# A change to a kernel

A Trainium2 kernel in Tile. Each change is traced through the code before it is run; then its result is given, and at the end why.

## The inputs

From the reference program:

~~~python
D_MODEL = 1024
BATCH = 1
SEQ = 512
DEPTH = 2
DEC_BATCH = 1
DEC_SEQ = 64
PAST_LEN = 512
CHUNK = 64
Q_BLOCK = 128
SB_HEADS = 4
SB_HD = 64
SB_W = SB_HEADS * SB_HD
GLA_HEADS = 4
GLA_DK = 32
GLA_DV = 64
GLA_QK_W = GLA_HEADS * GLA_DK
GLA_W = GLA_HEADS * GLA_DV
GLA_GATE_RANK = 16
GLA_TAU = 16.0
GLA_BLOCK = 16
MLA_HEADS = 8
MLA_Q_LORA = 256
MLA_KV_LORA = 128
MLA_NOPE = 64
MLA_ROPE = 32
MLA_V = 64
MLA_W = MLA_HEADS * MLA_V
ROPE_THETA = 10000.0
MIX_W = SB_W + GLA_W + MLA_W
N_IN = 3 * SB_W + 2 * GLA_QK_W + 2 * GLA_W + GLA_GATE_RANK + MLA_Q_LORA + MLA_KV_LORA + MLA_ROPE
MEM_LEN = 256
MEM_HEADS = 4
MEM_HD = 128
MEM_W = MEM_HEADS * MEM_HD
D_FF = -(-8 * D_MODEL // (3 * 256)) * 256
NORM_EPS = 1e-6
kernel_name = 'hybrid_sb_gla_mla_stream_step'
~~~

The reference program's inputs, by name, type and shape:

~~~text
x_prompt: float32 [1, 512, 1024]
x_sample: float32 [1, 64, 1024]
mem_prompt: float32 [1, 256, 1024]
cache_sb_k: float32 [2, 1, 512, 4, 64]
cache_sb_v: float32 [2, 1, 512, 4, 64]
state_gla: float32 [2, 1, 4, 32, 64]
cache_mla_latent: float32 [2, 1, 512, 128]
cache_mla_krope: float32 [2, 1, 512, 32]
cache_mem_k: float32 [2, 1, 256, 4, 128]
cache_mem_v: float32 [2, 1, 256, 4, 128]
g_mix_norm: float32 [2, 1024]
w_in: float32 [2, 1024, 1968]
w_gla_gate: float32 [2, 16, 128]
b_gla_gate: float32 [2, 128]
g_gla_out: float32 [2, 64]
g_sb_out: float32 [2, 64]
g_cq: float32 [2, 256]
w_uq: float32 [2, 256, 768]
g_qn: float32 [2, 64]
g_qr: float32 [2, 32]
g_kr: float32 [2, 32]
g_ckv: float32 [2, 128]
w_ukv: float32 [2, 128, 1024]
g_kn: float32 [2, 64]
g_mla_out: float32 [2, 64]
w_out: float32 [2, 1024, 1024]
g_cross_norm: float32 [2, 1024]
g_mem_norm: float32 [2, 1024]
w_cq: float32 [2, 1024, 512]
w_ck: float32 [2, 1024, 512]
w_cv: float32 [2, 1024, 512]
g_cqn: float32 [2, 128]
g_ckn: float32 [2, 128]
w_co: float32 [2, 512, 1024]
g_ffn_norm: float32 [2, 1024]
w_gate: float32 [2, 1024, 2816]
w_up: float32 [2, 1024, 2816]
w_down: float32 [2, 2816, 1024]
~~~

## The kernel

This version passes the check below. Parts that the changes do not touch are left out, as marked.

~~~python
from contextlib import ExitStack
import numpy as np
import concourse.bass as bass
import concourse.tile as tile
from concourse import mybir
from concourse.masks import make_identity
from concourse._compat import with_exitstack
F32 = mybir.dt.float32
F32R = mybir.dt.float32r
U32 = mybir.dt.uint32
AF = mybir.ActivationFunctionType
ALU = mybir.AluOpType
AX = mybir.AxisListType
DEPTH = 2
SLACK = 0.1
LAT = 0.35
# ... lines 17 to 19 left out
T = NP + NS
PAST = 512
HF = T // 2
KD = D // 128
D_FF = 2816
MEM = 256
EPS = 1e-6
TILES = [(0, 128), (128, 128), (256, 128), (384, 128), (512, 64)]
BIGN = 2304
MLA_SCALE = 96 ** -0.5
# ... lines 30 to 35 stand in the diff
        self.pe, self.last = 0.0, 0.0
        self.tiles, self.rings = {}, {}
    def tile(self, ap, tag, bufs):
        ring = self.rings.setdefault(tag, {"bufs": bufs, "held": []})
        self.record(ap).update(ring=ring, free=None)
        return ap
    def record(self, ap):
        t = ap.tensor
        r = self.tiles.get(t.name)
        if r is None:
            n = int(np.prod(t.shape[1:]))
            r = self.tiles[t.name] = {"w": np.zeros((4, n)), "r": np.zeros((4, n)), "last": 0.0, "kept": False,
                                      "ring": None, "free": 0.0, "eng": None}
        return r
    def room(self, tag):
        ring = self.rings.get(tag)
        if ring is None or len(ring["held"]) < ring["bufs"]:
            return 0.0
        return min((h["last"] for h in ring["held"] if not h["kept"]), default=1e9)
    def keep(self, ap):
        self.record(ap)["kept"] = True
    def view(self, a, ap):
        dims = list(ap.ap)
        ps, pn = dims[0]
# ... lines 60 to 65 left out
        return np.lib.stride_tricks.as_strided(a[:, lo:], [a.shape[0]] + [n for _, n in dims[1:]],
                                               [s[0]] + [abs(st) * s[1] for st, _ in dims[1:]])
    def bank(self, ap):
        return ap.space == bass.MemoryType.PSUM
    def cost(self, eng, op, aps, kw):
# ... lines 71 to 84 left out
        if kw.get("op") == ALU.pow:
# ... lines 86 to 89 left out
    def place(self, eng, ready, c):
# ... lines 91 to 93 left out
        i = next(i for i, (a, b) in enumerate(gaps) if max(a, ready) + c <= b)
        a, b = gaps[i]
        start = max(a, ready)
        gaps[i:i + 1] = [g for g in ([a, start], [start + c, b]) if g[1] - g[0] > 0.05]
        return start
    def note(self, eng, op, args, kw, result):
# ... lines 100 to 105 left out
        ready = 0.0
        for a in ins:
            if chip(a):
                r = self.record(a)
                w = r["w"] if self.bank(a) else self.view(r["w"], a)
                ready = max(ready, w.max() + (0.0 if r["eng"] == eng else LAT))
        for a in outs:
# ... lines 113 to 115 left out
            if r["free"] is None:
                ring = r["ring"]
                r["free"] = 0.0
                if len(ring["held"]) == ring["bufs"]:
                    old = min((h for h in ring["held"]), key=lambda h: (h["kept"], h["last"]))
                    ring["held"] = [h for h in ring["held"] if h is not old]
                    r["free"] = old["last"]
                ring["held"].append(r)
            if self.bank(a):
                ready = max(ready, r["free"] + LAT, r["r"].max() + LAT, 0.0 if eng == "pe" else r["w"].max())
            else:
                ready = max(ready, r["free"] + LAT, self.view(r["w"], a).max(), self.view(r["r"], a).max())
        if eng == "dma":
            nbytes = 4 * max(int(np.prod(a.shape)) for a in aps)
            end = ready + nbytes / 190e3 + 2.0
            if chip(outs[0]):
                end = self.last = self.place("dma", ready, nbytes / 190e3) + nbytes / 190e3 + 2.0
        else:
            c = self.cost(eng, op, aps, kw)
            if eng == "pe":
                start = max(self.pe, ready)
                self.pe = start + c
            else:
                start = self.place(eng, ready, c)
            end = start + c
            self.last = end
        for a in ins:
            if chip(a):
# ... lines 144 to 146 left out
                r["last"] = max(r["last"], end)
                if eng != "pe":
                    r["kept"] = False
        for a in outs:
            if chip(a):
# ... lines 152 to 154 left out
                r["last"] = max(r["last"], end)
# ... lines 156 to 158 left out
class Timed:
    def __init__(self, engine, name, tc, chain):
        self.engine, self.name, self.tc, self.clock, self.chain = engine, name, tc, tc.clock, chain
        self.key = name
    def __getattr__(self, op):
        fn = getattr(self.engine, op)
        def call(*args, **kw):
            r = fn(*args, **kw)
            if self.key in self.chain:
                if self.chain[self.key] is not None:
                    behind(self.tc, r.ins, self.chain[self.key])
                self.chain[self.key] = r.ins
            self.clock.note(self.name, op, args, kw, r)
            return r
        return call
class Engines:
    def __init__(self, tc):
        nc, self.chain = tc.nc, {}
        for attr, engine, name in (("tensor", nc.tensor, "pe"), ("scalar", nc.scalar, "act"), ("vector", nc.vector, "dve"),
                                   ("gpsimd", nc.gpsimd, "pool"), ("sync", nc.sync, "dma"), ("queue", nc.scalar, "dma"),
                                   ("pool_queue", nc.gpsimd, "dma")):
            setattr(self, attr, Timed(engine, name, tc, self.chain))
        self.pool_queue.key = "pool"
@with_exitstack
def tile_hybrid(ctx, tc, ins, outs):
    clock = tc.clock = Clock()
    nc = Engines(tc)
    I = ins
# ... lines 187 to 189 left out
    bp = ctx.enter_context(tc.tile_pool(name="bp", bufs=11))
    up = ctx.enter_context(tc.tile_pool(name="up", bufs=3))
    sp = ctx.enter_context(tc.tile_pool(name="sp", bufs=8))
    pp = ctx.enter_context(tc.tile_pool(name="pp", bufs=1, space=bass.MemoryType.PSUM))
    uid = [0]
    phase = ["in"]
    UB = {"u": 3, "j": 4, "kp": 3, "sg": 3, "R": 1, "oS": 2, "gate": 3}
    WB = {"wH": 3, "wL": 3}
    PB = {"D": 3, "S": 2, "T": 3}
    def nm(s):
        uid[0] += 1
        return f"{phase[0]}.{s}_{uid[0]}"
    def big(dt=F32, name="b"):
        return clock.tile(bp.tile([128, BIGN], dt, tag="big", name=nm(name)), "big", 11)
# ... lines 204 to 206 left out
    def take_turn(name):
# ... lines 208 to 210 left out
        turn["pool"] = turn["close"].enter_context(tc.tile_pool(name=name, bufs=2, reuse_waits="tile"))
    ctx.callback(lambda: turn["close"].close())
    take_turn("attn0")
    def u(tag="u", name=None):
        pool = up if tag in ("u", "R") else turn["pool"]
        return clock.tile(pool.tile([128, T], F32, tag=tag, name=nm(name or tag), bufs=UB[tag]), tag, UB[tag])
    def pt4(name="pt"):
        return clock.tile(turn["pool"].tile([128, 1024], F32, tag="pt", name=nm(name), bufs=2), "pt", 2)
    def small(n, tag="s"):
        bufs = {"s": 8, "y": 4}.get(tag, 1)
        return clock.tile(sp.tile([128, 16 if tag == "y" else 8], F32, tag=tag, name=nm(tag), bufs=bufs), tag, bufs)[:, :n]
    def small4():
        return clock.tile(sp.tile([128, 128], F32, tag="s4", name=nm("s4"), bufs=2), "s4", 2)
    def ps_(tag):
        return clock.tile(pp.tile([128, 512], F32, tag=tag, name=nm(tag), bufs=PB[tag]), tag, PB[tag])
# ... lines 226 to 230 left out
    def act(out, in_, func, **kw):
        name = TABLES.get(func)
# ... lines 233 to 241 left out
    def copyA(out, in_, scale=None):
        if scale is None:
            act(out, in_, AF.Copy)
        else:
            act(out, in_, AF.Identity, scale=scale)
# ... lines 247 to 251 left out
    def fetch_w(src, kt, n, src2=None):
# ... lines 253 to 277 left out
    for r0, g in ((16, "g_cross_norm"), (32, "g_ffn_norm"), (48, "g_mem_norm")):
# ... lines 279 to 282 left out
    for r0, g in ((72, "g_sb_out"), (74, "g_gla_out"), (76, "g_mla_out")):
# ... lines 284 to 329 left out
    def load_w(src, kt, n, src2=None, by="m"):
        return split_w(fetch_w(src, kt, n, src2), by)
    def split_w(raw, by="m", between=None):
        kt, n = raw.shape[1:]
# ... lines 334 to 352 left out
    def mm(out, l, r, first=True, last=True, more=False):
        nc.tensor.matmul(out, lhsT=l, rhs=r, start=first, stop=last, skip_group_check=more)
    def mm3(out, lH, lL, rH, rL, first, last, more=False):
# ... lines 356 to 361 left out
    def ws_steps(w, m0, kt, aH, aL, evac, halves=(0, 1), tag="D"):
        ph = phase[0]
# ... lines 364 to 384 left out
    class XNorm:
# ... lines 386 to 390 left out
        def split(self, k, cs):
            g = gT[:, self.g0 + k:self.g0 + k + 1]
            copyA(self.h(k)[:, cs], X[:, k, cs], scale=g)
            stt(self.l(k)[:, cs], X[:, k, cs], g, self.h(k)[:, cs], MUL, SUB)
        def add(self, k):
            self.split(k, slice(0, T))
            s = u()
            act(s, X[:, k, :], AF.Square)
            if k:
                tt(s, s, self.acc, ADD, None if k == KD - 1 else nc.gpsimd)
            self.acc = s
# ... lines 402 to 408 left out
        def Rn(self):
            if self.cols is None:
                self.cols = small(5, "Rn")
                pt = ps_("T")
                for t, (r0, rn) in enumerate(TILES):
# ... lines 414 to 421 left out
    class WNorm:
        def __init__(self, g0):
            self.g0, self.acc = g0, [None, None]
            self.x = [big(name="xs") for _ in range(2)]
        def add(self, k, a):
            x = X[:, k, a * HF:(a + 1) * HF]
            copyA(self.x[a][:, k * HF:(k + 1) * HF], x, scale=gT[:, self.g0 + k:self.g0 + k + 1])
            s = u()[:, 0:HF]
            act(s, x, AF.Square)
            if k:
                tt(s, s, self.acc[a], ADD)
            self.acc[a] = s
        def finish(self, a):
# ... lines 435 to 441 left out
            if a == 0:
                H, L = big(F32R, "bH"), big(F32R, "bL")
                for q, x in enumerate((b11, b21)):
# ... lines 445 to 454 left out
            self.sides.append([(P, P, 0), (Q, Q, 0)])
        def sums(self):
# ... lines 457 to 460 left out
            Ha, La, Hb, Lb = (big(F32R, "bT") for _ in range(4))
# ... lines 462 to 478 left out
    def wino_w(src):
        raw = fetch_w(src, KD, 256)
        a11, a12, a21, a22 = (raw[:, q * 4:q * 4 + 4, m * 128:(m + 1) * 128] for m in range(2) for q in range(2))
        def split(x, own):
            H, L = (clock.tile((turn["pool"] if own else wp).tile([128, 1024], F32R, tag=tag, name=nm(tag),
                                                                  bufs=2 if own else WB[tag]), tag, 2 if own else WB[tag])
                    for tag in (("sH", "sL") if own else ("wH", "wL")))
            n = x.shape[1] * 128
            H, L = (y[:, 0:n].rearrange("p (k n) -> p k n", n=128) for y in (H, L))
            split_to(x, H, L)
            return H, L
        def sums():
            return clock.tile(turn["pool"].tile([128, 1024], F32, tag="sum", name=nm("sum"), bufs=2), "sum",
                              2).rearrange("p (k n) -> p k n", n=128)
        out = {}
        A = split(raw[:, :, 0:128], False)
# ... lines 495 to 499 left out
        B = split(s, True)
# ... lines 501 to 504 left out
        C = split(z, True)
        out[7], out[3] = (C, 0), (C, 4)
        out[4] = (split(a22, False), 0)
        return out
    def winograd(w, xf, put):
        def product(d, p, more=False):
# ... lines 511 to 513 left out
        def keep(d):
            c = clock.tile(turn["pool"].tile([128, HF], F32, tag="part", name=nm("part"), bufs=4), "part", 4)
            copyA(c, d)
# ... lines 517 to 526 left out
        y = ps_("S")[:, 0:HF]
# ... lines 528 to 552 left out
    ps = ps_("T")
    nc.tensor.transpose(ps[:, 0:16], gmix, ident[0:16, 0:16])
    nc.vector.tensor_copy(gT[:, 0:16], ps[:, 0:16])
    def gains():
        ps = ps_("T")
        nc.tensor.transpose(ps[:, 0:84], grow, ident[0:84, 0:84])
        nc.vector.tensor_copy(gT[:, 16:84], ps[:, 16:84])
        stt(gT[:, 78:80], gT[:, 78:80], MLA_SCALE, gT[:, 80:82], MUL, MUL)
        nc.vector.tensor_scalar(gT[:, 70:72], gT[:, 70:72], MEM_SCALE, None, op0=MUL)
        nc.vector.memset(blk, 1.0)
        nc.gpsimd.affine_select(blk, blk, pattern=[[-16, 8]], compare_op=ALU.is_ge, fill=0.0, base=0, channel_multiplier=1)
        nc.gpsimd.affine_select(blk, blk, pattern=[[16, 8]], compare_op=ALU.is_ge, fill=0.0, base=15, channel_multiplier=-1)
        trilf = u("u", "trilf")[:, 0:128]
        nc.vector.memset(trilf, 1.0)
        nc.gpsimd.affine_select(trilf, trilf, pattern=[[1, 128]], compare_op=ALU.is_ge, fill=0.0, base=0, channel_multiplier=-1)
        nc.gpsimd.affine_select(trilf, trilf, pattern=[[-16, 8], [0, 16]], compare_op=ALU.is_ge, fill=0.0, base=0, channel_multiplier=1)
        nc.gpsimd.tensor_copy(trilm, trilf)
        return
        yield
# ... lines 572 to 577 left out
    def x_rstd(t0, t1):
        d = ps_("T")
        diags = u("u", "dg")
        for t in range(t0, t1):
# ... lines 582 to 584 left out
            mm(d[:, (t - t0) * 128:(t - t0) * 128 + n], ones_x[0:n, :], dg)
        c0, c1 = TILES[t0][0], sum(TILES[t1 - 1])
        copyA(xn0.rows[:, c0:c1], d[:, 0:c1 - c0], scale=float(D))
    for t, (c0, n) in enumerate(TILES):
        if t < 3:
            x_squares(t, n)
        for i in range(0, KD, 4):
# ... lines 592 to 597 left out
            else:
                copyA(X[:, i:i + 4, c0:c0 + n], src)
        def splits(k0, k1):
            for k in range(k0, k1):
                xn0.split(k, slice((t // 2 - 1) * HF, t // 2 * HF))
# ... lines 603 to 605 left out
            splits(4, KD)
        if t == 4:
            x_rstd(0, 3)
            splits(0, KD)
    for t in (3, 4):
        x_squares(t, TILES[t][1])
    rstd_small(ss[:, 3:5], 1.0)
    x_rstd(3, 5)
    nc.chain.clear()
# ... lines 615 to 642 stand in the diff
            ln = task["line"]
            if ln:
# ... lines 645 to 657 stand in the diff
                    x["after"] = tag[6:] if tag and tag.startswith("after ") else None
                    if tag == "d" or x["after"]:
                        x["ready"], x["tag"] = 0.0, "D"
                    else:
                        x["ready"], x["tag"] = clock.last, tag
                except StopIteration:
                    self.tasks = [y for y in self.tasks if y is not x]
                    self.end(x)
                self.start()
            assert not any(ln["units"] for ln in self.lines), "a unit waits for an event that never comes"
# ... lines 668 to 678 left out
    def memory_turn(l, out):
        H = out["H"] = big(F32R, "mH")[:, 0:KD * MEM].rearrange("p (k c) -> p k c", c=MEM)
        L = out["L"] = big(F32R, "mL")[:, 0:KD * MEM].rearrange("p (k c) -> p k c", c=MEM)
        for t in range(2):
            for i in range(0, KD, 4):
# ... lines 684 to 687 left out
                for j in range(4):
                    g = gT[:, 48 + 8 * l + i + j:49 + 8 * l + i + j]
                    cs = slice(t * 128, (t + 1) * 128)
                    copyA(H[:, i + j, cs], d[:, j * 128:(j + 1) * 128], scale=g)
                    stt(L[:, i + j, cs], d[:, j * 128:(j + 1) * 128], g, H[:, i + j, cs], MUL, SUB)
                yield "T"
    def memory_kv(l, out, od):
# ... lines 695 to 700 left out
        for which, name in ((0, "w_ck"), (1, "w_cv")):
            for c in range(2):
                w = load_w(I[name][l, :, c * 256:(c + 1) * 256], KD, 256, by="k")
                for t in range(2):
# ... lines 705 to 708 left out
                    rows = slice(t * 128, (t + 1) * 128)
# ... lines 710 to 718 left out
                    copyA(kn, ps.rearrange("p (h d) -> p h d", d=128))
# ... lines 720 to 726 left out
                    def turn(c=c, t=t, kn=kn):
# ... lines 728 to 730 left out
                        copyA(mkT[:, 2 * c:2 * c + 2, t * 128:(t + 1) * 128],
                              pt[:, 0:256].rearrange("p (h c) -> p h c", c=128))
                    od.later(turn)
# ... lines 734 to 738 left out
    def put_y(t, k0, k1):
        phase[0] = "out"
# ... lines 741 to 750 left out
        else:
            copyA(y, d[0:n, 0:(k1 - k0) * 128])
        nc.sync.dma_start((y_p[0, c0:c0 + n, :] if t < 4 else y_s[0])[:, k0 * 128:k1 * 128], y)
    def layer(l, xn):
        wi = I["w_in"][l]
        gbl = layer_gains(l)
        phase[0] = f"win{l}"
        od = Order()
        st, mem = {}, {}
        W = f"win{l}"
        oSB = [u("oS", "qo") for _ in range(2)]
        sbk = big(name="sbk")[:, 0:2176].rearrange("p (a t) -> p a t", t=1088)
        sbv = big(name="sbv").rearrange("p (t c) -> p t c", c=256)
        def nat(c0, n, fn, fn2=None, c1=None, n1=0):
            w = load_w(wi[:, c0:c0 + n], KD, n, None if c1 is None else wi[:, c1:c1 + n1], by="k")
            n += n1
            for t, (r0, rn) in enumerate(TILES):
# ... lines 768 to 772 left out
                if fn2 is not None:
                    od.later(lambda a=(t, r0, rn, x): fn2(*a))
                yield "d"
        def ka_out(t, r0, rn):
# ... lines 777 to 780 left out
            copyA(kn, pt[0:rn, 0:256])
            dst = o_kp[l, 0, r0:r0 + rn] if t < 4 else o_ks[l, 0]
            nc.sync.dma_start(dst.rearrange("p h d -> p (h d)"), kn)
        def va1(t, r0, rn, ps):
            copyA(sbv[0:rn, t, :], ps, scale=xn.Rn[0:rn, t:t + 1])
            dst = o_vp[l, 0, r0:r0 + rn] if t < 4 else o_vs[l, 0]
            nc.sync.dma_start(dst.rearrange("p h d -> p (h d)"), sbv[0:rn, t, :])
        def sb_past():
            nc.sync.dma_start(sbv[:, 5:9, :], I["cache_sb_v"][l, 0].rearrange("(t p) h d -> p t (h d)", p=128))
            pk = [u("j", "pk")[:, 0:512].rearrange("p (t c) -> p t c", c=256) for _ in range(2)]
            for t in range(0, 4, 2):
                nc.sync.dma_start(pk[t // 2],
                                  I["cache_sb_k"][l, 0, t * 128:(t + 2) * 128].rearrange("(t p) h d -> p t (h d)", p=128))
            yield "T"
            for t in range(4):
                pt = ps_("T")
                for p in range(2):
                    tr(pt[:, p * 128:(p + 1) * 128], pk[t // 2][:, t % 2, p * 128:(p + 1) * 128])
                copyA(sbk[:, :, T + t * 128:T + (t + 1) * 128], pt[:, 0:256].rearrange("p (a c) -> p a c", c=128))
                yield "T"
        def cq1(t, r0, rn, ps):
            j = u("j")[0:rn]
            ss = small(1)[0:rn]
            copyA(j[:, 256:512], ps, scale=xn.Rn[0:rn, t:t + 1])
# ... lines 805 to 808 left out
        def cq2(t, r0, rn, j):
# ... lines 810 to 813 left out
            for p in range(2):
                g = gT[:, 64 + 2 * l + p:65 + 2 * l + p]
                copyA(cT[:, p, r0:r0 + rn], pt[:, p * 128:p * 128 + rn], scale=g)
                stt(cT[:, 2 + p, r0:r0 + rn], pt[:, p * 128:p * 128 + rn], g, cT[:, p, r0:r0 + rn], MUL, SUB)
            od.event(f"cT{t}")
        def lat_T(src, rn, c0):
# ... lines 820 to 822 left out
            copyA(lat[:, 0, c0:c0 + rn], pt[:, 0:rn])
            tt(lat[:, 1, c0:c0 + rn], pt[:, 0:rn], lat[:, 0, c0:c0 + rn], SUB)
        def ckv1(t, r0, rn, ps):
            raw, krn = st["ckv"][0:rn, t, :], st["krn"]
            copyA(raw, ps[:, 0:160], scale=xn.Rn[0:rn, t:t + 1])
# ... lines 828 to 833 left out
            ln, k1 = raw[:, 0:128], raw[:, 128:160]
# ... lines 835 to 841 left out
            stt(ln, ln, ss[:, 0:1], gbl[0:rn, 0:128], MUL, MUL)
            nc.sync.dma_start(o_latp[l, 0, r0:r0 + rn] if t < 4 else o_lats[l, 0], ln)
            return ln
        def lat_past():
            pl = u("j", "pl")[:, 0:512].rearrange("p (t c) -> p t c", c=128)
            nc.sync.dma_start(pl, I["cache_mla_latent"][l, 0].rearrange("(t p) c -> p t c", p=128))
            nc.sync.dma_start(st["krn"][:, 5:9, :], I["cache_mla_krope"][l, 0].rearrange("(t p) c -> p t c", p=128))
            yield "T"
            for t in range(4):
                lat_T(pl[:, t, :], 128, T + t * 128)
                yield "T"
        def vg1(t, r0, rn, ps):
            copyA(st["vg"][0:rn, t, :], ps, scale=xn.Rn[0:rn, t:t + 1])
        def win():
            G = st["G"] = big4(name="G")
            vgx = st["vgx"] = big(name="vg")
            st["vg"] = vgx[:, 0:1280].rearrange("p (t c) -> p t c", c=256)
            st["vga"] = vgx[:, 1280:1360].rearrange("p (t c) -> p t c", c=16)
            st["ckv"] = vgx[:, 1360:2160].rearrange("p (t c) -> p t c", c=160)
            st["lat"] = big(F32R, name="lat")[:, 0:2176].rearrange("p (a t) -> p a t", t=1088)
            st["krn"] = turn["pool"].tile([128, 288], F32, tag="krn", name=nm("krn"), bufs=1).rearrange("p (t c) -> p t c", c=32)
            w = load_w(wi[:, 768:1024], KD, 256) if l else w_first
            for a in range(2):
                for p in range(2):
                    yield from ws_steps(w, p * 128, KD, xn.h, xn.l,
                                        lambda a, cs, d: tt(G[:, p, cs], d, xn.R[:, cs], MUL), [a])
            yield from nat(1808, 160, ckv1, lambda t, r0, rn, ln: lat_T(ln, rn, r0), 1200, 96)
# ... lines 869 to 879 stand in the diff
                    yield from ws_steps(w, p * 128, KD, xn.h, xn.l,
                                        lambda a, cs, d: tt(sbk[:, p, cs], d, xn.R[:, cs], MUL), [a])
                for t in ([0, 1], [2, 3, 4])[a]:
                    od.later(lambda t=t: ka_out(t, *TILES[t]))
            yield from nat(512, 256, va1)
            od.event("va")
            yield "after glan"
            w = load_w(wi[:, 1296:1552], KD, 256)
            for p in range(2):
                def ev(a, cs, d):
                    tt(G[:, 2 + p, cs], d, xn.R[:, cs], MUL)
                    s = u()[:, 0:HF]
                    act(s, G[:, 2 + p, cs], AF.Sigmoid)
                    tt(G[:, 2 + p, cs], G[:, 2 + p, cs], s, MUL, nc.gpsimd)
                yield from ws_steps(w, p * 128, KD, xn.h, xn.l, ev)
            od.event("rg")
            yield "after glan"
            st["cT"] = big4(F32R, name="cT")
            yield from nat(1552, 256, cq1, cq2)
            od.event("win")
        def tile_attention(i, banks, score, weights, v, put):
            n = 128 * (i + 1)
            at, prs = {}, []
            for b, heads in enumerate(banks):
                w = len(heads) * n
                ps = ps_("S")[:, 0:w]
                for g, h in enumerate(heads):
                    score(h, ps[:, g * n:(g + 1) * n])
                    at[h] = (b, g * n)
                prs.append((w, weights(ps, len(heads), n)))
            yield "T"
            PT = pt4("PT").rearrange("p (b c) -> p b c", b=2)
            po = None
            for b, (w, pr) in enumerate(prs):
                pt = ps_("T")
                if po is None:
                    po = pt
# ... lines 917 to 920 left out
                else:
                    copyA(PT[:, b, 0:w], pt[:, 0:w])
            clock.keep(po)
            yield
            pairs = sorted({h // 2 for h in at})
            for q, p in enumerate(pairs):
                for j in range(i + 1):
                    for hh in range(2):
                        b, c = at[2 * p + hh]
                        mm(po[hh * 64:hh * 64 + 64, q * 128:(q + 1) * 128], v(j, 2 * p + hh),
                           PT[:, b, c + j * 128:c + (j + 1) * 128], j == 0, j == i)
            put(pairs, po[:, 0:128 * len(pairs)])
        def sample_pv(pr, vpast, vnew, p, oS, r0=0):
# ... lines 934 to 940 left out
            copyA(PT[r0:r0 + 64, 512:640], p2[0:64, 0:128])
            clock.keep(pt)
            yield
            po = pt[:, 0:64]
            for j in range(5):
                for hh in range(2):
                    h = 2 * p + hh
                    c = j * 128 + hh * 64
                    if j < 4:
                        mm(po[hh * 64:hh * 64 + 64, :], vpast(j, h), PT[:, c:c + 64], j == 0, False)
                    else:
                        mm(po[hh * 64:hh * 64 + 64, :], vnew(h), PT[r0:r0 + 64, c:c + 64], False, True)
            copyA(oS, po)
        def sb_units():
            def weights(ps, G, n):
                kp = u("kp")[:, 0:G * n]
                sg = u("sg")[:, 0:G * n]
# ... lines 958 to 960 left out
                for tl, fill in ((k3, 1.0), (s3, 0.0)):
                    nc.gpsimd.affine_select(tl[:, :, n - 128:n], tl[:, :, n - 128:n], pattern=[[0, G], [-1, 128]],
                                            compare_op=ALU.is_gt, fill=fill, base=0, channel_multiplier=1)
                for g in range(G):
# ... lines 965 to 968 left out
            def unit(i, banks):
                cs = slice(i * 128, (i + 1) * 128)
                def score(h, ps):
                    r = slice(h % 2 * 64, h % 2 * 64 + 64)
                    mm(ps, oSB[h // 2][r, cs], sbk[r, h // 2, 0:128 * (i + 1)])
                def put(pairs, po):
                    for q, p in enumerate(pairs):
                        copyA(oSB[p][:, cs], po[:, q * 128:(q + 1) * 128])
                return tile_attention(i, banks, score, weights, lambda j, h: sbv[:, j, h * 64:h * 64 + 64], put)
            def sample(p):
                oS = oSB[p][:, 512:576]
                psp = ps_("S")
                psn = ps_("S")[:, 0:64]
                for hh in range(2):
                    r = slice(hh * 64, hh * 64 + 64)
                    mm(psp[r, :], oS[r], sbk[r, p, T:T + 512])
                    mm(psn[r, :], oS[r], sbk[r, p, 512:576])
# ... lines 986 to 990 left out
                for tl, fill in ((kp, 1.0), (sg, 0.0)):
                    for hh in range(2):
                        nc.gpsimd.affine_select(tl[hh * 64:hh * 64 + 64, 512:576], tl[hh * 64:hh * 64 + 64, 512:576],
# ... lines 994 to 1006 left out
        def mlaq_units():
            hold = {}
            def unit(a, t, r0, rn):
# ... lines 1010 to 1012 left out
                d = ps_("S")[0:rn, 0:384]
                for k in range(2):
                    mm3(d, cT[:, k, r0:r0 + rn], cT[:, 2 + k, r0:r0 + rn], w[0](k, 0, 384), w[1](k, 0, 384), k == 0, k == 1)
                if a and t == 4:
                    od.event("mlaqw")
                s = small(8)[0:rn]
                q3 = u("j")[0:rn, 0:384]
                copyA(q3, d)
# ... lines 1021 to 1041 left out
                copyA(qT[a][0:96, :, r0:r0 + rn], pt[0:96, :, 0:rn], scale=gT[0:96, 78 + l:79 + l])
            for a in range(2):
                for t, (r0, rn) in enumerate(TILES):
                    yield [f"cT{t}", "sb", "rg"], unit(a, t, r0, rn), None
        mix = {}
        def mix_put(name, p, np, v, cs=slice(0, T)):
# ... lines 1048 to 1054 left out
        def wout(name, row, np):
            n = 2048 // np
            mH, mL = (lambda k, i=i: mix[name][i][:, k, :] for i in range(2))
            for c in range(D // n):
                w = load_w(I["w_out"][l, row:row + np * 128, c * n:(c + 1) * n], np, n)
                halves = [(a,) for a in range(2)] if name == "mla" and c == 0 else [(0, 1)]
                for hs in halves:
                    if hs == (1,):
                        yield "after mlas"
                        st["xc"] = XNorm(16 + 8 * l)
                    for m in range(n // 128):
                        i = c * (n // 128) + m
                        yield from ws_steps(w, m * 128, np, mH, mL, x_add(i), hs)
                        if name == "mla" and hs[-1]:
                            st["xc"].add(i)
        def gla():
            G, vgx, vg, vga = (st[x] for x in ("G", "vgx", "vg", "vga"))
# ... lines 1072 to 1081 left out
            for t, (r0, rn) in enumerate(TILES[:4]):
                tr(pt[0:16, r0:r0 + rn], vga[0:rn, t, :])
            copyA(agT[:, 0:512], pt[0:16, :])
            pt = ps_("T")
            tr(pt[0:16, 0:64], vga[0:64, 4, :])
            copyA(agT[:, 512:576], pt[0:16, 0:64])
# ... lines 1088 to 1090 left out
            for a in range(2):
                cs = slice(a * HF, (a + 1) * HF)
                d = ps_("T")[:, 0:HF]
                mm(d, wg, agT[:, cs])
# ... lines 1095 to 1109 left out
            qtx = st["qtx"] = big4(name="qtx")
            nc.gpsimd.memset(qtx, 0.0)
            kt, kdT = G[:, 0, :], G[:, 1, :]
            for h in range(4):
                s = slice(32 * h, 32 * h + 32)
                stt(qtx[s, h, :], G[s, 0, :], GLA_SCALE, eb[s, :], MUL, MUL)
            tt(kt, kdT, enb, MUL)
# ... lines 1117 to 1123 left out
            def states(t, r0, rn):
# ... lines 1125 to 1128 left out
                nb = rn // 16
# ... lines 1130 to 1132 left out
                copyA(kd, pt[0:rn, 0:128])
                yield "S"
                ps = ps_("S")
                for hp in range(2):
                    vm = pt4("vm").rearrange("p (h n d) -> p h n d", h=2, n=8)
                    for hh in range(2):
                        h = 2 * hp + hh
                        tt(vm[0:rn, hh, 0:nb, :], vg[0:rn, t, h * 64:h * 64 + 64].unsqueeze(1).broadcast_to([rn, nb, 64]),
                           blk[0:rn, 0:nb].unsqueeze(2).broadcast_to([rn, nb, 64]), MUL, nc.vector if hh else nc.gpsimd)
                    if hp:
                        clock.keep(ps)
                    yield
                    for hh in range(2):
                        h = 2 * hp + hh
                        nc.tensor.matmul(ps[32 * h:32 * h + 32, 0:nb * 64], lhsT=kd[:, 32 * h:32 * h + 32],
                                         rhs=vm[0:rn, hh, 0:nb, :].rearrange("p n d -> p (n d)"), start=True, stop=True,
                                         tile_position=(0, 32 * h))
                src = ps[:, 0:nb * 64].rearrange("p (n d) -> p d n", d=64)
                copyA(st["U"][:, :, 1 + 8 * t:9 + 8 * t] if t < 4 else Us[:, :, 1:5], src)
            def gate(p):
                g = G[:, 2 + p, :]
                tt(g, g, G[:, 1 - p, :], MUL)
# ... lines 1155 to 1159 left out
                    sl = st["Uf"][:, c * 264:(c + 1) * 264]
                    nc.vector.tensor_tensor_scan(sl, Dp.rearrange("p d n -> p (d n)"), sl, 0.0, op0=MUL, op1=ADD)
                nc.vector.tensor_tensor_scan(Usf, Ds.rearrange("p d n -> p (d n)"), Usf, 0.0, op0=MUL, op1=ADD)
                sf = small4()
                nc.gpsimd.tensor_copy(sf[:, 0:64], st["U"][:, :, 32])
                nc.gpsimd.tensor_copy(sf[:, 64:128], Us[:, :, 4])
                nc.sync.dma_start(o_sp[l, 0].rearrange("h k v -> (h k) v"), sf[:, 0:64])
                nc.sync.dma_start(o_ss[l, 0].rearrange("h k v -> (h k) v"), sf[:, 64:128])
                yield "T"
# ... lines 1169 to 1189 stand in the diff
            od.line([(["scans"], out(t, r0, rn), None) for t, (r0, rn) in enumerate(TILES)], 2, name="glao")
            od.line([(["glao"], o_norm(G[:, 1 - p, :], bd64, 74 + l, G[:, 1 - p, :]), None) for p in range(2)], 2, name="glan", tag="T")
            od.line([(["glan", "rg", "win"], gate(p), None) for p in range(2)], 1, name="gla", tag="T")
            yield "T"
        wkv = [None]
        def kv_tile(c0, rn, kr, kT, kc, vdst):
            if wkv[0] is None:
                wkv[0] = load_w(I["w_ukv"][l], 1, 1024, by="k")
            w, lat = wkv[0], st["lat"]
            ks = []
            vdst = vdst()
            for a in range(2):
                d = ps_("S")[0:rn]
# ... lines 1203 to 1208 left out
                copyA(k[:, :, 0:64], d3[:, :, 0:64])
                act(sq, k[:, :, 0:64], AF.Square)
                copyA(vdst[a].rearrange("p (h c) -> p h c", c=64), d3[:, :, 64:128])
# ... lines 1212 to 1215 left out
                ks.append(k)
            yield "T"
            for a in range(2):
# ... lines 1219 to 1221 left out
                copyA(kT()[a][0:96, :, kc:kc + rn], pt[0:96, :, 0:rn])
# ... lines 1223 to 1227 left out
        def kv_units():
            yield ["win", "mlaqw"], kv_room("p"), "roomp"
# ... lines 1230 to 1246 left out
        def mlap_units():
            def weights(ps, G, n):
                p3 = ps.rearrange("p (g n) -> p g n", n=n)
                nc.vector.memset(p3[0:64, :, n - 64:n], -1e30)
                s = small(2 * G)
                nc.vector.tensor_reduce(s[:, G:2 * G], p3, axis=AX.X, op=ALU.max, negate=True)
                pr = u("sg", "pr")[:, 0:G * n]
                for g in range(G):
                    act(pr[:, g * n:(g + 1) * n], ps[:, g * n:(g + 1) * n], AF.Exp, bias=s[:, G + g:G + g + 1],
                        accum_out=s[:, g:g + 1])
                nc.vector.reciprocal(s[:, 0:G], s[:, 0:G])
                for g in range(G):
                    nc.vector.tensor_scalar(pr[:, g * n:(g + 1) * n], pr[:, g * n:(g + 1) * n], s[:, g:g + 1], None, op0=MUL)
                return pr
            def unit(i, banks):
                cs = slice(i * 128, (i + 1) * 128)
                def score(h, ps):
                    mm(ps, qT[h // 4][0:96, h % 4, cs], st["kTp"][h // 4][0:96, h % 4, 0:128 * (i + 1)])
                def put(pairs, po):
                    for q, p in enumerate(pairs):
                        copyA(oM(p)[:, cs], po[:, q * 128:(q + 1) * 128])
                return tile_attention(i, banks, score, weights,
                                      lambda j, h: st["vp"][:, j * 512 + h * 64:j * 512 + h * 64 + 64], put)
            for i in range(4):
# ... lines 1271 to 1276 left out
                for p, banks in enumerate(units):
                    yield [f"kvp{i}", "sb", "rg", "mlaq"], unit(i, banks), f"mlap{p}" if i == 3 else None
        def mlas(p):
            oS = oM(p)
            psp = ps_("S")
            psn = ps_("S")[:, 0:64]
            vs = st["vs"]
            for hh in range(2):
                h = 2 * p + hh
                q = qT[h // 4][0:96, h % 4, 512:576]
                k = st["kTs"][h // 4][0:96, h % 4, :]
                rows = slice(hh * 64, hh * 64 + 64)
                mm(psp[rows, :], q, k[:, 0:512])
                mm(psn[rows, :], q, k[:, 512:576])
# ... lines 1291 to 1296 left out
            act(pr[:, 512:576], psn, AF.Exp, bias=s[:, 1:2], accum_out=s[:, 3:4])
            tt(s[:, 2:3], s[:, 2:3], s[:, 3:4], ADD)
            nc.vector.reciprocal(s[:, 0:1], s[:, 2:3])
            nc.vector.tensor_scalar(pr, pr, s[:, 0:1], None, op0=MUL)
            yield "T"
            yield from sample_pv(pr, lambda j, h: vs[:, j * 512 + h * 64:j * 512 + h * 64 + 64],
                                 lambda h: vs[64 * (h // 4):64 * (h // 4) + 64, 2048 + (h % 4) * 64:2112 + (h % 4) * 64],
                                 p, oS[:, 512:576], 64 * (p // 2))
            yield "T"
# ... lines 1306 to 1314 stand in the diff
        od.line([(["va", "glan"] + need, gen, done) for need, gen, done in sb_units()], 2, name="sb")
        od.line([(["sb", "rg"], o_norm(oSB[p], bd64, 72 + l, then=lambda v, p=p: mix_put("sb", p, 2, v)), None)
                 for p in range(2)], 1, name="sbn", tag="T")
        phase[0] = f"mlaq{l}"
        od.line(mlaq_units(), 3, name="mlaq", tag="S")
        phase[0] = f"mlak{l}"
        od.line(kv_units(), 2, name="kv", tag="T")
        phase[0] = f"mlap{l}"
        od.line(mlap_units(), 2, name="mlap")
        phase[0] = f"mlas{l}"
        od.line([([f"mlap{p}"], mlan(p), None) for p in range(4)], 2, name="mlan", tag="T")
        od.line([(["kv", "mlan"], mlas(p), None) for p in range(4)], 4, name="mlas")
        phase[0] = f"wout{l}"
        od.line([(["glan"], memory_norm(l, mem), "mem")], 1, tag="T")
# ... lines 1329 to 1335 stand in the diff
        mkT, mv = mem["k"], mem["v"]
        skv = big(name="skv")
        skT = skv[:, 0:1024].rearrange("p (h c) -> p h c", c=MEM)
        sv = skv[:, 1024:2048].rearrange("p (t c) -> p t c", c=512)
        qc = big4(name="qc")
        oc = {}
        def sample_memory():
            sk = pt4("sk").rearrange("p (t c) -> p t c", c=512)
            nc.sync.dma_start(sk, I["cache_mem_k"][l, 0].rearrange("(t p) h d -> p t (h d)", p=128))
            nc.sync.dma_start(sv, I["cache_mem_v"][l, 0].rearrange("(t p) h d -> p t (h d)", p=128))
            yield "T"
            for t in range(2):
# ... lines 1348 to 1350 left out
                copyA(skT[:, :, t * 128:(t + 1) * 128], pt.rearrange("p (h c) -> p h c", c=128))
                yield "T"
        def cq():
            for c in range(2):
                w = load_w(I["w_cq"][l, :, c * 256:(c + 1) * 256], KD, 256)
                for m in range(2):
# ... lines 1357 to 1359 left out
                    od.add(o_norm(o, ones_x, 70 + l, qc[:, h, :], scale=8.0), 0, clock.last, None, f"qc{h}")
        def ca(hp, t):
            ps = ps_("S")
            if t < 4:
                for hh in range(2):
                    mm(ps[:, hh * 256:(hh + 1) * 256], qc[:, 2 * hp + hh, t * 128:(t + 1) * 128], mkT[:, 2 * hp + hh, :])
                n, nh = 512, 2
            else:
                for hh in range(2):
                    mm(ps[hh * 64:hh * 64 + 64, 0:256], qc[:, 2 * hp + hh, 512:576], skT[:, 2 * hp + hh, :])
# ... lines 1370 to 1374 left out
            for hh in range(nh):
                act(pr[:, hh * 256:(hh + 1) * 256], ps[:, hh * 256:(hh + 1) * 256], AF.Exp,
                    bias=s[:, 2 + hh:3 + hh], accum_out=s[:, 4 + hh:5 + hh])
            nc.vector.reciprocal(s[:, 0:nh], s[:, 4:4 + nh])
            for hh in range(nh):
                nc.vector.tensor_scalar(pr[:, hh * 256:(hh + 1) * 256], pr[:, hh * 256:(hh + 1) * 256], s[:, hh:hh + 1],
                                        None, op0=MUL)
            yield "T"
            pt = po = ps_("T")
# ... lines 1384 to 1386 left out
            copyA(PT, pt[:, 0:n])
            clock.keep(po)
            yield
            if t < 4:
                for hh in range(2):
                    for j in range(2):
                        mm(po[:, hh * 128:(hh + 1) * 128], mv[:, j, (2 * hp + hh) * 128:(2 * hp + hh + 1) * 128],
                           PT[:, (2 * hh + j) * 128:(2 * hh + j + 1) * 128], j == 0, j == 1)
                po3 = po[:, 0:256].rearrange("p (h c) -> p h c", c=128)
            else:
                for hh in range(2):
                    for j in range(2):
                        mm(po[:, hh * 64:(hh + 1) * 64], sv[:, j, (2 * hp + hh) * 128:(2 * hp + hh + 1) * 128],
                           PT[:, j * 128 + hh * 64:j * 128 + hh * 64 + 64], j == 0, j == 1)
                po3 = po[:, 0:128].rearrange("p (h c) -> p h c", c=64)
# ... lines 1402 to 1404 left out
            cs = slice(TILES[t][0], TILES[t][0] + TILES[t][1])
# ... lines 1406 to 1408 left out
        def co(step):
# ... lines 1410 to 1421 left out
            for m in range(8):
                yield from ws_steps(w, m * 128, len(ks), lambda k: oc["H"][:, ks[k], :], lambda k: oc["L"][:, ks[k], :], x_add(m),
                                    (a,), "DTS"[m % 3] if step == 2 else "D")
                if step:
                    xf.add(m, a)
            if step:
                xf.finish(a)
        od.add(sample_memory())
        od.add(cq(), 10)
        for hp in range(2):
            od.line([([f"qc{2 * hp}", f"qc{2 * hp + 1}"], ca(hp, t), f"ca{hp}{t}") for t in range(5)], 3, name=f"ca{hp}")
        od.line([(["ca0"], co(0), None), (["ca10", "ca11", "ca12"], co(1), None), (["ca1"], co(2), None)], 1, 10, tag="D")
        od.run()
        phase[0] = f"ffn{l}"
        take_turn(f"ffn{l}")
        nxt = [None]
        def gated(p, aH, aL, k0):
            cs = lambda a: slice(a * HF, (a + 1) * HF)
            done, done2 = [0, 0], [0, 0]
            s = [u("gate") for _ in range(2)]
            def gate(m, a, d, c):
                tt(s[m][:, cs(a)], d, c, ADD)
                done[m] += 1
                if done[m] == 2:
                    act(s[m], s[m], AF.Silu)
            run(winograd(wino_w(I["w_gate"][l, :, p * 256:(p + 1) * 256]), xf, gate))
            t = [u() for _ in range(2)]
# ... lines 1449 to 1454 left out
            run(winograd(wino_w(I["w_up"][l, :, p * 256:(p + 1) * 256]), xf, up_))
        def first(aH, aL):
# ... lines 1457 to 1459 left out
            for m in range(2):
                H, L = (clock.tile(turn["pool"].tile([128, 1024], F32R, tag=tag, name=nm(tag), bufs=2), tag, 2)
                        .rearrange("p (k n) -> p k n", n=128) for tag in ("sH", "sL"))
                split_to(raw[:, :, m * 128:(m + 1) * 128], H, L)
                parts.append((H, L))
            ws[1] = [lambda k, c0, c1, i=i: parts[c0 // 128][i][:, k, :] for i in range(2)]
            s, t = [u("gate") for _ in range(2)], [u() for _ in range(2)]
            n = 0
            for a in range(2):
                cs = slice(a * HF, (a + 1) * HF)
# ... lines 1470 to 1484 left out
        def down(gi, p0, kt, aH, aL):
            last = gi == len(FFN_GROUPS) - 1
            if last and l + 1 < DEPTH:
                nxt[0] = XNorm(8 * (l + 1))
            n = 2048 // kt
            for c in range(4):
                if c * 256 % n == 0:
                    w = load_w(I["w_down"][l, p0 * 256:p0 * 256 + kt * 128, c * 256:c * 256 + n], kt, n)
                steps = [(m, a) for m in range(2) for a in range(2)]
                if last and nxt[0] is None and c == 3:
                    steps = [(m, a) for a in range(2) for m in range(2)]
                for i, (m, a) in enumerate(steps):
                    run(ws_steps(w, (c * 256 + m * 128) % n, kt, lambda k: aH[:, k, :], lambda k: aL[:, k, :],
                                 x_add(2 * c + m), [a], "DTS"[(4 * c + i) % 3]))
                    if nxt[0] is not None and a:
                        nxt[0].add(2 * c + m)
                    if last and nxt[0] is None:
                        for part in Y_ORDER.get((c, i), []):
# ... lines 1503 to 1506 left out
        for gi, (p0, np) in enumerate(FFN_GROUPS):
            aH, aL = big4(F32R, "actH"), big4(F32R, "actL")
            for i in range(np):
                phase[0] = f"ffn{l}"
# ... lines 1511 to 1514 left out
                if pending is not None:
                    run(pending) if i == np - 1 else next(pending)
            pending = down(gi, p0, 2 * np, aH, aL)
        phase[0] = f"ffn{l}"
        run(pending)
# ... lines 1520 to 1522 left out
    def run(g):
        for _ in g:
            pass
# ... lines 1526 to 1542 left out
def kernel(**inputs):
# ... lines 1544 to 1553 left out
    for i, shape in enumerate(_OUTS):
        outs.append(nc.dram_tensor(f"out_{i}_dram", shape, F32, kind="ExternalOutput").ap())
# ... lines 1556 to 1559 left out
~~~

## The check

Each version is built for the chip and then run in the instruction-level simulator with its race detector on. The run must end, and the outputs must be finite and agree with the reference within bounds. A version can fail by a data race, a semaphore race, a deadlock, NaN or inf, wrong values, a read of memory that it has not written, or a refusal by the build. The simulator fills memory that was never written with NaN and refuses most reads of bytes that still belong to an earlier tile. Tile gives a tile its slot at its first write; tiles of one tag take their slots in the order in which the code first writes them, while other ready work may be reordered; a deadlock over slots is found when the kernel is built.

## Change 1, to the kernel above

~~~diff
--- before.py
+++ after.py
@@ -30,6 +30,7 @@
 MEM_SCALE = 128 ** -0.5
 GLA_SCALE = 32 ** -0.5
 FFN_GROUPS = [(0, 1), (1, 2), (3, 2), (5, 2), (7, 2), (9, 2)]
+STEPS = ""
 class Clock:
     def __init__(self):
         self.gaps = {e: [[0.0, 1e9]] for e in ("act", "dve", "pool", "dma")}
@@ -615,28 +616,31 @@
     class Order:
         def __init__(self):
             self.tasks, self.lines, self.events, self.n = [], [], {}, 0
-        def add(self, gen, rank=0, ready=0.0, line=None, done=None, tag="T"):
+            self.count, self.taken = {}, []
+        def add(self, gen, rank=0, ready=0.0, line=None, done=None, tag="T", name="x"):
             self.n += 1
+            k = self.count[name] = self.count.get(name, -1) + 1
             self.tasks.append({"rank": rank, "ready": ready, "n": self.n, "gen": gen, "line": line, "done": done,
-                               "ph": phase[0], "tag": tag, "after": None})
+                               "ph": phase[0], "tag": tag, "after": None, "name": f"{name}{k}"})
         def later(self, fn, tag="T"):
             def once():
                 fn()
                 return
                 yield
-            self.add(once(), 0, clock.last, tag=tag)
+            self.add(once(), 0, clock.last, tag=tag, name="T" if phase[0][:3] == "win" else "Y")
         def event(self, name):
             self.events[name] = clock.last
         def line(self, units, depth=2, rank=0, name=None, tag="S"):
             self.lines.append({"units": list(units), "depth": depth, "rank": rank, "live": 0, "name": name, "ph": phase[0],
-                               "tag": tag})
+                               "tag": tag, "letter": "abcdefghijklmnopqr"[len(self.lines)]})
         def start(self):
             for ln in self.lines:
                 while ln["units"] and ln["live"] < ln["depth"] and set(ln["units"][0][0]) <= set(self.events):
                     need, gen, done = ln["units"].pop(0)
                     ln["live"] += 1
                     phase[0] = ln["ph"]
-                    self.add(gen, ln["rank"], max((self.events[x] for x in need), default=0.0), ln, done, ln["tag"])
+                    self.add(gen, ln["rank"], max((self.events[x] for x in need), default=0.0), ln, done, ln["tag"],
+                             ln["letter"])
         def end(self, task):
             if task["done"]:
                 self.event(task["done"])
@@ -645,13 +649,18 @@
                 ln["live"] -= 1
                 if not ln["units"] and not ln["live"] and ln["name"]:
                     self.event(ln["name"])
-        def run(self):
+        def run(self, steps=None):
+            steps = [w.split("*")[0] for w in (steps or "").split() for _ in range(int((w + "*1").split("*")[1]))]
             self.start()
             while self.tasks:
-                at = lambda x: max(x["ready"], clock.room(x["tag"]))
                 free = [x for x in self.tasks if x["after"] is None or x["after"] in self.events]
-                now = max(clock.pe + SLACK, min(at(x) for x in free))
-                x = min((x for x in free if at(x) <= now), key=lambda x: (x["rank"], at(x), x["n"]))
+                if steps:
+                    x = next(x for x in free if x["name"] == steps[len(self.taken)])
+                else:
+                    at = lambda x: max(x["ready"], clock.room(x["tag"]))
+                    now = max(clock.pe + SLACK, min(at(x) for x in free))
+                    x = min((x for x in free if at(x) <= now), key=lambda x: (x["rank"], at(x), x["n"]))
+                self.taken.append(x["name"])
                 phase[0] = x["ph"]
                 try:
                     tag = next(x["gen"])
@@ -869,11 +878,11 @@
             od.event("qk")
             yield from nat(1024, 256, vg1)
             od.event("vg")
-            od.add(lat_past())
+            od.add(lat_past(), name="S")
             w = load_w(wi[:, 0:256], KD, 256)
             for p in range(2):
                 yield from ws_steps(w, p * 128, KD, xn.h, xn.l, lambda a, cs, d: tt(oSB[p][:, cs], d, xn.R[:, cs], MUL))
-            od.add(sb_past())
+            od.add(sb_past(), name="Z")
             w = load_w(wi[:, 256:512], KD, 256)
             for a in range(2):
                 for p in range(2):
@@ -1169,21 +1178,29 @@
             def out(t, r0, rn):
                 nb = rn // 16
                 ps = ps_("S").rearrange("p (h c) -> p h c", c=128)
-                mm(ps[0:rn, :, 0:rn], kt[:, r0:r0 + rn], qtx[:, :, r0:r0 + rn])
+                for h in range(4):
+                    s = slice(32 * h, 32 * h + 32)
+                    nc.tensor.matmul(ps[0:rn, h, 0:rn], lhsT=kt[s, r0:r0 + rn], rhs=qtx[s, h, r0:r0 + rn], start=True, stop=True,
+                                     tile_position=(32 * h, 0))
                 at = u()[:, 0:512].rearrange("p (h c) -> p h c", c=128)
                 nc.gpsimd.memset(at[0:rn, :, 0:rn], 0.0)
                 nc.vector.copy_predicated(at[0:rn, :, 0:rn], trilm[0:rn, 0:rn].unsqueeze(1).broadcast_to([rn, 4, rn]),
                                           ps[0:rn, :, 0:rn])
                 yield "T"
                 po = ps_("T").rearrange("p (h c) -> p h c", c=128)
+                at5, po5 = (x[:, :, 0:rn].rearrange("p h (n b c) -> p h n b c", b=2, c=16) for x in (at, po))
                 for h in range(4):
-                    mm(po[0:64, h, 0:rn], vg[0:rn, t, h * 64:h * 64 + 64], at[0:rn, h, 0:rn], h == 0, False)
+                    for b in range(2):
+                        mm(po5[64 * b:64 * b + 64, h, :, b, :], vg[0:rn, t, h * 64:h * 64 + 64], at5[0:rn, h, :, b, :], h == 0, False)
                 for n in range(nb):
                     S = st["U"][:, :, 8 * t + n] if t < 4 else Us[:, :, n]
-                    mm(po[0:64, :, 16 * n:16 * n + 16], S, qtx[:, :, r0 + 16 * n:r0 + 16 * n + 16], False, n == nb - 1)
-                for p in range(2):
-                    copyA(G[0:64, 1 - p, r0:r0 + rn], po[0:64, 2 * p, 0:rn])
-                    nc.vector.tensor_copy(G[64:128, 1 - p, r0:r0 + rn], po[0:64, 2 * p + 1, 0:rn])
+                    b = n % 2
+                    mm(po[64 * b:64 * b + 64, :, 16 * n:16 * n + 16], S, qtx[:, :, r0 + 16 * n:r0 + 16 * n + 16], False, n >= nb - 2)
+                for b in range(2):
+                    for hh, copy in enumerate((copyA, nc.vector.tensor_copy)):
+                        dst = G[64 * hh:64 * hh + 64, 0:2, r0:r0 + rn].rearrange("p a (n b c) -> p a n b c", b=2, c=16)
+                        for p in range(2):
+                            copy(dst[:, 1 - p, :, b, :], po5[64 * b:64 * b + 64, 2 * p + hh, :, b, :])
             phase[0] = f"gla{l}"
             od.line([(["vg"], states(t, r0, rn), None) for t, (r0, rn) in enumerate(TILES)], 1, name="states", tag="T")
             od.line([(["states"], scans(), None)], 1, name="scans")
@@ -1306,9 +1323,9 @@
             yield from o_norm(oS[:, 512:576], bd64, 76 + l, then=lambda v: mix_put("mla", p, 4, v, slice(512, 576)))
         def mlan(p):
             return o_norm(oM(p)[:, 0:512], bd64, 76 + l, then=lambda v: mix_put("mla", p, 4, v, slice(0, 512)))
-        od.add(win(), 10)
+        od.add(win(), 10, name="W")
         if l == 0:
-            od.add(gains(), 0, 35.0)
+            od.add(gains(), 0, 35.0, name="G")
         phase[0] = f"gla{l}"
         od.line([(["qk"], gla(), "glaprep")], 1, tag="T")
         phase[0] = f"sb{l}"
@@ -1329,7 +1346,7 @@
         od.line([(["mem"], memory_turn(l, mem), "memt")], 1, 0, tag="T")
         od.line([(["win", "memt"], memory_kv(l, mem, od), "memx"), (["gla", "win"], wout("gla", 256, 2), "wo1"),
                  (["sbn"], wout("sb", 0, 2), "wo0"), (["mlan"], wout("mla", 512, 4), None)], 1, 10, tag="D")
-        od.run()
+        od.run(STEPS.replace("G0", "") if l else STEPS)
         xc = st["xc"]
         od = Order()
         phase[0] = f"cross{l}"
~~~

### Trace

1. The hunks, in order.
- `STEPS = ""`: a new module string.
- `Order`: `add` gains `name`, `__init__` gains `count` and `taken`; `later` names tasks "T" or "Y"; `line` gains `letter`, indexed by `len(self.lines)` into an 18-letter string.
- `run(steps)`: parses a step list; the clock-driven choice moves under `else`.
- `lat_past` and `sb_past` get names only.
- `out`, scores: one matmul into `ps` (tag "S", [128, 512] fp32) becomes four, with K = 32 partitions each and `tile_position=(32 * h, 0)`.
- `out`, values: `po` (tag "T") is written on partitions 0:64 and 64:128 by block parity through `po5`; the state matmuls use `b = n % 2`; four ScalarE and four VectorE copies go into `G`.
- `win` and `gains` get names.
- `od.run(STEPS.replace("G0", "") if l else STEPS)`.

2. Does the scheduler order change? `STEPS` is empty, so `(steps or "").split()` is `[]` and `if steps:` is false in both layers. The `else` branch repeats the old three lines. The `Clock` sees different instructions in `out`, so the chosen order of units may shift, but the rule is the old one. `len(self.taken)` is used only under `if steps`.

3. Does `letter` run off its string? The lines of the first `Order` in a layer: gla, sb, sbn, mlaq, kv, mlap, mlan, mlas, memory_norm, memory_turn and the wout line make 11. Inside `gla()` come states, scans, glao, glan and gla, which brings the count to 16, with the largest index 15. The string "abcdefghijklmnopqr" has 18 letters. Lines 1117 to 1123 and 1155 to 1159 are left out and could add lines; two more would still fit. The cross `Order` has 3 lines. The printed code stays in range.

4. Score matmuls, values. For head h, `s = slice(32h, 32h+32)`, `lhsT=kt[s, r0:r0+rn]` is [32, rn] and `rhs=qtx[s, h, r0:r0+rn]` is [32, rn]. `qtx` is zeroed by `nc.gpsimd.memset(qtx, 0.0)` and filled only at `qtx[s, h, :]`, so the old K = 128 product equals the new K = 32 product per head. Operands start at partitions 0, 32, 64, 96, matching the row of `tile_position`; the output starts at PSUM partition 0, matching column 0. The position is legal as the Trainium skill (TensorE: Matmul & The Clock Gate) states it. Each `start=True` clears bits of the bank but not data, and nothing accumulates, so the four column ranges would each hold their own result.

5. Score matmuls, bank. `ps = ps_("S")` is one tile of 512 fp32 per partition, 2048 bytes, one bank. Running h by hand for t = 0 (rn = 128):
- h = 0: row tile 0, columns 0:128, partitions 0:128.
- h = 1: row tile 32, columns 128:256, partitions 0:128.
- h = 2: row tile 64, columns 256:384.
- h = 3: row tile 96, columns 384:512.
For t = 4 (rn = 64) the columns are h·128 to h·128+64 on partitions 0:64, two quadrants, the same bank.
All four write the same bank and the same quadrants from four different row tiles, issued back to back with no other instruction between them.

6. Does anything keep those four apart in time? The same TensorE page says matmuls in distinct row groups run concurrently, starting about 4 ns apart; they start and finish in program order, which leaves them overlapping. The Trainium skill (PSUM — Partial Sum Buffer) says different row tiles may not access one bank at the same time, that software must synchronise them, and that such writes to one bank × quadrant raise the collision error at 4 or more fp32 columns per matmul; here there are 128 or 64. Tile gives two TensorE instructions queue order only, which does not cover different row tiles, and the four outputs share a single tile. The loop carries no wait. The contrast in `states` is real: `tile_position=(0, 32 * h)` varies the column tile and writes `ps[32*h:32*h+32]`, disjoint quadrants, which is permitted. The new loop is a same-bank conflict between unordered TensorE writes, met at the first `out` unit of layer 0 on every schedule.

7. `at5` and `po5` views. For rn = 128, `(n b c)` gives n = 4; for rn = 64, n = 2. `at5` is a view over all 128 partitions and is sliced `[0:rn]` before use, so only bytes written by the `memset` and `copy_predicated` on `at[0:rn, :, 0:rn]` are read. Forming a view reads nothing.

8. Accumulation flags in `po`. Order of issue: (h0,b0) start, partitions 0:64; (h0,b1) start, partitions 64:128; then h = 1 to 3 with `start=False`. The first start clears bits on quadrants 0 and 1, the second on quadrants 2 and 3, so neither disturbs the other. Heads 1 to 3 find cleared bits in their own columns and overwrite. A strided output sets bits only where it writes: half b, head h, blocks of parity b. The state matmul n = 0 writes `po[0:64, :, 0:16]`, parity 0, bits set, adds. n = 1 writes `po[64:128, :, 16:32]`, parity 1, adds. n = 7 writes `po[64:128, :, 112:128]`, and n = 6 and 7 carry `stop`. For nb = 4 the stops fall on n = 2 and 3. All these matmuls take operands from partition 0, one row tile. Sums come out right. Whether the group check accepts the interleaving is not shown.

9. Copies into `G`. `po5[64b:64b+64, 2p+hh, :, b, :]` reads exactly the parity-b blocks written in half b, so no unwritten PSUM is read. Destination `G[64hh:64hh+64, 1-p, ...]` receives head 2p+hh, as before, and both b values cover all columns r0:r0+rn. `G[:, 0, r0:r0+rn]` aliases `kt`, read earlier by the score matmuls of the same t; the dependency on those bytes is tracked by Tile. ScalarE and VectorE read one bank, a cross-engine pair that Tile serialises. Each copy has one PSUM input, fp32, element-aligned; partition starts are 0 or 64.

10. Space. No new tile, tag or `bufs` value appears; PSUM stays at 3 + 2 + 3 = 8 banks. A shifted unit order could in principle expose a slot cycle at build, but no printed line points to one.

11. Weighing. The scheduler edits are inert and the parity split of `po` computes the same values. The one fault traced is in steps 5 and 6: four row-tile matmuls writing one PSUM bank with no ordering between them, certain on every schedule. A refusal over the same pattern or over the group flags is possible but not shown by any printed line, and ranks second. The forecast is a PSUM bank conflict reported as a data race in the first `out` unit.

Verdict before the run: it fails with a data race (chance of passing: 14 in 100).

### Result

The version failed with a data race.

~~~text
PsumBankConflict: PSUM bank conflict (core 0): PE WRITE(gla0.S_175_1263) and the earlier PE WRITE(gla0.S_175_1263) both use PSUM bank 6, partitions 0-31, and nothing orders them: the earlier instruction is PE instruction #653 and engine PE is only synchronized with PE instructions through #598. PSUM collision: two Tensor Engine matmuls from different row tiles (stationary operands at SBUF partitions 0 and 32, tiling mode 32x128) write the same PSUM bank quadrant (partitions 0-127 and 0-127) without ordering. The PE array runs different row tiles of one tiling mode concurrently; on trn2 this is NRT error 1004 (PSUM_COLLISION) at 4 or more fp32 columns per matmul and silently wrong sums at 1-2 columns.
Prior Instruction I-1264 :  PE Matmult out=[dt.float32@gla0.S_175_1263_set:[[512, 128], [1, 128]]] in=[dt.float32@gla0.qtx_105_759_set:[[2304, 32], [1, 128]], dt.float32@win0.G_46_282_set:[[2304, 32], [1, 128]]] start_tensor_calc=True stop_tensor_calc=True tile_size=(32, 128) tile_position=(0, 0) 
Current Instruction I-1265 :  PE Matmult out=[dt.float32@gla0.S_175_1263_set+128:[[512, 128], [1, 128]]] in=[dt.float32@gla0.qtx_105_759_set+74304:[[2304, 32], [1, 128]], dt.float32@win0.G_46_282_set+73728:[[2304, 32], [1, 128]]] start_tensor_calc=True stop_tensor_calc=True tile_size=(32, 128) tile_position=(32, 0) 
~~~

## Trying a fix

Steps 5 and 6 found it: I-1264 and I-1265 are heads 0 and 1, stationary partitions 0 and 32, output offsets 0 and 128 of `gla0.S_175_1263`, bank 6. Four separate banks do not fit beside `PB`'s eight, so one full-height product over the zero-filled `qtx` removes the row tiles.

~~~diff
--- before.py
+++ after.py
@@ -1179,8 +1179,5 @@
                 nb = rn // 16
                 ps = ps_("S").rearrange("p (h c) -> p h c", c=128)
-                for h in range(4):
-                    s = slice(32 * h, 32 * h + 32)
-                    nc.tensor.matmul(ps[0:rn, h, 0:rn], lhsT=kt[s, r0:r0 + rn], rhs=qtx[s, h, r0:r0 + rn], start=True, stop=True,
-                                     tile_position=(32 * h, 0))
+                mm(ps[0:rn, :, 0:rn], kt[:, r0:r0 + rn], qtx[:, :, r0:r0 + rn])
                 at = u()[:, 0:512].rearrange("p (h c) -> p h c", c=128)
                 nc.gpsimd.memset(at[0:rn, :, 0:rn], 0.0)
~~~

The scores again come from one instruction on one row tile, so no pair of row tiles meets in bank 6. The parity split of `po`, its eight copies and the step machinery stay. Its two column tiles write disjoint quadrants, and each half has its own start and stop. What remains is a second fault that the first hid, in the interleaved groups or the strided views, or a changed unit order that exposes a slot cycle. Neither looks likely. Chance of passing: 87 in 100.

The patched version passed the check.

The run confirms that with the score loop gone the build and the simulator accept the rest: the parity split of `po`, its eight copies and the inert step machinery. It was not run on a chip. The patch cures the fault, since one matmul now writes the bank and no wait is added. It gives up the row-tiled scores with K = 32.

## Why change 1 failed

The deciding rule stands in the message and in the Trainium skill (PSUM — Partial Sum Buffer): different row tiles of one tiling mode run concurrently and may not write one bank quadrant together, and disjoint columns do not help. Before the change a single matmul wrote all four heads' scores, so no second row tile existed.

A chip would be harmed: both sources give error 1004 at 4 or more fp32 columns per matmul, and these have 128 or 64 (not run on a chip).

The trace in hindsight. Steps 5 and 6 decided it, and they hold.

The patched version differs from the failing one only in this loop, so its pass settles, for the build and the simulator only, the doubts of step 3 (`letter` range), step 8 (group check on the parity split of `po`) and step 10 (slot cycle). The refusal ranked second in step 11 did not occur. Step 3 counted over left-out lines; steps 8 and 10 left the group check and a slot cycle open.

To carry over. When a change splits one matmul into several on different row tiles, check whether their outputs lie in one PSUM bank on the same 32-partition quadrants, and if so whether anything beyond queue order orders them. Different columns of one tile do not separate them; different column tiles on disjoint quadrants do.
